# A change to a kernel

A Trainium2 kernel in Tile. Each change is traced through the code before it is run; then its result is given, and at the end why.

## The inputs

From the reference program:

~~~python
D_MODEL = 2048
BATCH = 1
SEQ = 256
DEPTH = 2
N_MIXERS = 2
N_CONF = (DEPTH + 1) // 2
N_MAMBA = DEPTH // 2
CONF_KERNEL = 31
D_FF = 4 * D_MODEL
MB_EXPAND = 2
D_INNER = MB_EXPAND * D_MODEL
MB_HEADDIM = 64
MB_HEADS = D_INNER // MB_HEADDIM
MB_GROUPS = 8
MB_HPG = MB_HEADS // MB_GROUPS
MB_STATE = 128
MB_CONV = 4
MB_CHUNK = 128
MB_CONV_CH = D_INNER + 2 * MB_GROUPS * MB_STATE
MB_IN_COLS = 2 * D_INNER + 2 * MB_GROUPS * MB_STATE + MB_HEADS
EPS = 1e-6
kernel_name = "hybrid_conformer_conv_mamba2_ssd_adaln"
_drawn_inputs = setup_inputs
def setup_inputs(seed: int = 0) -> dict:
    key = jax.random.key(seed)
    ks = jax.random.split(key, 32)
    f32 = jnp.float32
    def nrm(k, shape, scale):
        return jax.random.normal(k, shape, f32) * scale
    dt0 = jnp.exp(jax.random.uniform(ks[20], (N_MAMBA, MB_HEADS), f32, np.log(1e-3), np.log(1e-1)))
    dt_bias = dt0 + jnp.log(-jnp.expm1(-dt0))
    a_log = jnp.log(jax.random.uniform(ks[21], (N_MAMBA, MB_HEADS), f32, 1.0, 16.0))
    return {
        "x": nrm(ks[0], (BATCH, SEQ, D_MODEL), 1.0),
        "c": nrm(ks[1], (BATCH, D_MODEL), 1.0),
        "w_mod": nrm(ks[2], (DEPTH, D_MODEL, 6 * D_MODEL), 0.5 * D_MODEL ** -0.5),
        "b_mod": nrm(ks[3], (DEPTH, 6 * D_MODEL), 0.02),
        "norm_mix_g": 1.0 + nrm(ks[4], (DEPTH, D_MODEL), 0.02),
        "norm_mlp_g": 1.0 + nrm(ks[5], (DEPTH, D_MODEL), 0.02),
        "final_norm_g": 1.0 + nrm(ks[6], (D_MODEL,), 0.02),
        "cf_w_pw1": nrm(ks[7], (N_CONF, D_MODEL, 2 * D_MODEL), D_MODEL ** -0.5),
        "cf_b_pw1": nrm(ks[8], (N_CONF, 2 * D_MODEL), 0.02),
        "cf_w_dw": nrm(ks[9], (N_CONF, CONF_KERNEL, D_MODEL), CONF_KERNEL ** -0.5),
        "cf_b_dw": nrm(ks[10], (N_CONF, D_MODEL), 0.02),
        "cf_ln_g": 1.0 + nrm(ks[11], (N_CONF, D_MODEL), 0.02),
        "cf_ln_b": nrm(ks[12], (N_CONF, D_MODEL), 0.02),
        "cf_w_pw2": nrm(ks[13], (N_CONF, D_MODEL, D_MODEL), D_MODEL ** -0.5),
        "cf_b_pw2": nrm(ks[14], (N_CONF, D_MODEL), 0.02),
        "mb_w_in": nrm(ks[15], (N_MAMBA, D_MODEL, MB_IN_COLS), D_MODEL ** -0.5),
        "mb_conv_w": nrm(ks[16], (N_MAMBA, MB_CONV, MB_CONV_CH), MB_CONV ** -0.5),
        "mb_conv_b": nrm(ks[17], (N_MAMBA, MB_CONV_CH), 0.02),
        "mb_dt_bias": dt_bias,
        "mb_a_log": a_log,
        "mb_d": 1.0 + nrm(ks[18], (N_MAMBA, MB_HEADS), 0.02),
        "mb_norm_g": 1.0 + nrm(ks[19], (N_MAMBA, D_INNER), 0.02),
        "mb_w_out": nrm(ks[22], (N_MAMBA, D_INNER, D_MODEL), D_INNER ** -0.5),
        "mlp_w1": nrm(ks[23], (DEPTH, D_MODEL, D_FF), D_MODEL ** -0.5),
        "mlp_w2": nrm(ks[24], (DEPTH, D_FF, D_MODEL), D_FF ** -0.5),
    }
def setup_inputs(seed=0):
    import zlib
    import numpy as np
    out = dict(_drawn_inputs(seed))
    spreads = {}
    factors = {'norm_mix_g': 6.126,
     'norm_mlp_g': 4.384,
     'final_norm_g': 7.93,
     'cf_b_pw1': 8.0,
     'cf_b_dw': 6.936,
     'cf_ln_g': 8.0,
     'cf_ln_b': 8.0,
     'cf_b_pw2': 8.0,
     'mb_conv_b': 54.687,
     'mb_d': 64.0,
     'mb_norm_g': 64.0}
    for name, (base, spread) in spreads.items():
        noise = np.random.default_rng([zlib.crc32(name.encode()), seed]).standard_normal(out[name].shape)
        drawn = base * np.exp(spread * noise) if base else spread * noise
        out[name] = __import__('jax').numpy.asarray(drawn.astype(out[name].dtype))
    for name, factor in factors.items():
        out[name] = (out[name] * factor).astype(out[name].dtype)
    return out
~~~

## The kernel

This version passes the check below. Parts that the changes do not touch are left out, as marked.

~~~python
import numpy as np
from contextlib import ExitStack
import concourse.bass as bass
import concourse.tile as tile
from concourse import mybir
from concourse.masks import make_identity
F32 = mybir.dt.float32
F32R = mybir.dt.float32r
AF = mybir.ActivationFunctionType
ALU = mybir.AluOpType
PSUM = bass.MemoryType.PSUM
DRAM = bass.MemoryType.DRAM
P = 128
T = 256
D = 2048
NT = D // P
FF = 8192
TAPS = 31
HEADS = 64
GROUPS = 8
Q = 128
EPS = 1e-6
NEG = -1.0e30
SH1, SC1, G1, SH2, SC2, G2 = range(6)
def spread(n, slots):
    return [(i + 1) * n // slots - i * n // slots for i in range(slots)]
AHEAD, AHEAD_IN, AHEAD_OUT = 150, 200, 300
AHEAD_EMPTY = 60
AHEAD_GLU, AHEAD_CHAIN, AHEAD_NORM = 40, 400, 200
LATER = (G1, SC2, SH2, G2)
RATE_PW1 = spread(8, 20)
BETWEEN = 4, 6
RATE_PW2 = [2, 1, 1, 1] + spread(13, 12)
RATE_OPEN = spread(12, 12)
RATE_MLP = spread(80, 116) + [0] * 50
RATE_OUT = spread(24, 32)
FIRST = 3
OPEN = 3
ACT_TAPS = 24
DIAG, PE_TAPS, FEW_TAPS = 3, 15, 12
EARLY = [(0, G1, g) for g in range(4)] + [(0, s, g) for g in range(4) for s in (SC2, SH2)]
PE_GROUPS = {(0, G1, g) for g in range(4)} | {(0, SC2, 0)}
_FIELDS = [
    ("c", 16), ("b_mod", 192), ("norm_mix_g", 32), ("norm_mlp_g", 32), ("final_g", 16),
    ("b_pw1", 32), ("w_dw", 16 * TAPS), ("b_dw", 16), ("ln_g", 16), ("ln_b", 16), ("b_pw2", 16),
    ("conv_w", 48 * 4), ("conv_b", 48), ("d_skip", 32), ("norm_g", 32), ("dt_bias", 1), ("a_log", 1),
]
OFF = {}
# ... lines 49 to 52 left out
NPAR = _o
def _cols(v):
    return np.asarray(v).reshape(-1, P).T
def _tiles(w, cols=512, kt=4):
    k, n = w.shape
    return np.ascontiguousarray(
        w.reshape(k // (kt * P), kt, P, n // cols, cols).transpose(3, 0, 2, 1, 4))
# ... lines 60 to 83 left out
    wm = a["w_mod"].reshape(2, D, 6, NT, P)
# ... lines 85 to 88 left out
    diag = np.zeros((DIAG, P, PE_TAPS, P), f)
# ... lines 90 to 106 left out
OUT_SHAPE = (2, P, D)
def unlayout(o):
    return np.ascontiguousarray(o.reshape(1, T, D))
def lag(n):
    for _ in range(n):
        yield
class Trunk:
    def __init__(self, ctx, nc, tc, a):
        self.nc, self.tc, self.a = nc, tc, a
        pool = lambda n, **kw: ctx.enter_context(tc.tile_pool(name=n, **kw))
        self.one = pool("one", bufs=1)
        self.big = pool("big", bufs=1)
        self.wp = pool("wp", bufs=1)
        self.tp = pool("tp", bufs=2)
        self.mm = pool("mm", bufs=6, space=PSUM)
        self.ms = pool("ms", bufs=2, space=PSUM)
        self.dr = pool("dr", bufs=1, space=DRAM)
        self.uid = 0
        self.jobs = []
        self.todo = []
        self.ahead = AHEAD
        self.ring, self.rings = 0, ("wm", "hid", "hid")
        self.mod = {}
        self.rows_left = []
        self.prologue()
    def nm(self, s):
        self.uid += 1
        return f"{s}_{self.uid}"
    def t(self, tag, shape, dt=F32, bufs=None):
        kw = {} if bufs is None else {"bufs": bufs}
        return self.tp.tile(shape, dt, tag=tag, name=self.nm(tag), **kw)
    def b(self, tag, shape, dt=F32, bufs=4):
        return self.big.tile(shape, dt, tag=tag, name=self.nm(tag), bufs=bufs)
    def bank(self, pool, tag):
        return pool.tile([P, 512], F32, tag=tag, name=self.nm(tag))
    def col(self, field, i, n=1):
        o = OFF[field] + i
        return self.par[:, o:o + n]
    def const(self, name, shape):
        return self.one.tile(shape, F32, tag=name, name=name)
    def prologue(self):
        nc, a = self.nc, self.a
        self.h = [self.b("h", [P, 4, T]) for _ in range(4)]
        self.par = self.const("par", [P, NPAR])
        scb = self.const("scb", [P, D])
        self.scb = scb
        self.ones = self.const("ones", [P, P])
        nc.gpsimd.memset(self.ones, 1.0)
        nc.sync.dma_start(out=scb, in_=a["crow"].broadcast_to([P, D]))
        nc.scalar.dma_start(out=self.par, in_=a["par"])
        for g in range(4):
            nc.sync.dma_start(out=self.h[g], in_=a["xT"][g])
        for i in range(2):
            v = scb[:, i * 1024:(i + 1) * 1024]
            nc.scalar.activation(out=v, in_=v, func=AF.Silu)
        self.scol = self.const("scol", [P, NT])
        nc.scalar.activation(out=self.scol, in_=self.col("c", 0, NT), func=AF.Silu)
        self.ident = self.const("ident", [P, P])
        make_identity(nc, self.ident)
        self.mask = self.const("mask", [P, Q])
        nc.gpsimd.memset(self.mask, 0.0)
        nc.gpsimd.affine_select(out=self.mask, in_=self.mask, pattern=[[1, Q]],
                                compare_op=ALU.is_ge, fill=NEG, base=0, channel_multiplier=-1)
        self.eps = self.const("eps", [P, 1])
        nc.gpsimd.memset(self.eps, EPS)
        self.sel = self.t("bT", [P, T], bufs=1)[:, :P]
        nc.gpsimd.memset(self.sel, 0.0)
        for t in range(4):
            nc.gpsimd.memset(self.sel[32 * t:32 * t + 1, :], 1.0)
    def mod_tile(self, layer, seg, kg):
        key = (layer, seg, kg)
        if key not in self.mod:
            self.mod[key] = self.one.tile([P, 4], F32, tag=f"mod{layer}{seg}{kg}",
                                          name=f"mod{layer}{seg}{kg}")
        return self.mod[key]
    def gemv(self, layer, seg, ct, halves=False):
        nc = self.nc
        self.ring += 1
        tag = self.rings[self.ring % len(self.rings)]
        w = self.b(tag, [P, D], bufs=4 if tag == "hid" else 2)
        self.stream(w, self.a["wmT"][layer, seg, ct])
        g, i = divmod(ct, 4)
        m = self.mod_tile(layer, seg, g)
        if (layer, seg, g) in PE_GROUPS:
            if i == 0:
                self.row_sums = self.bank(self.mm, "mm")
            for t in range(4):
                kt = 4 * i + t
                self.pe = nc.tensor.matmul(
                    self.row_sums[32 * t:32 * t + 32, :], lhsT=self.scol[:, kt:kt + 1].broadcast_to([P, 32]),
                    rhs=w[:, t * 512:(t + 1) * 512], start=i == 0, stop=i == 3, skip_group_check=True).ins
            if i == 3:
                row = self.t("t2", [P, 512], bufs=3)
                nc.scalar.copy(out=row, in_=self.row_sums)
                self.rows_left.append((row, m, layer, seg, g))
                if len(self.rows_left) > 1:
                    self.columns()
            return
        nc.vector.scalar_tensor_tensor(out=w, in0=w, scalar=1.0, in1=self.scb, op0=ALU.mult,
                                       op1=ALU.mult, accum_out=m[:, i:i + 1])
        if halves and i == 1:
            self.mod_done(layer, seg, g, 0, 2)
        elif i == 3:
            self.mod_done(layer, seg, g, 2 if halves else 0, 4)
    def columns(self):
        nc = self.nc
        row, m, layer, seg, g = self.rows_left.pop(0)
        ps = self.bank(self.mm, "mm")
        with self.tc.issue_after(self.pe):
            for j in range(4):
                nc.tensor.matmul(ps[:, j:j + 1], lhsT=row[:, j * P:(j + 1) * P], rhs=self.sel[:, :1],
                                 start=j == 0, stop=True, skip_group_check=True)
        nc.scalar.copy(out=m, in_=ps[:, :4])
        self.mod_done(layer, seg, g)
    def mod_done(self, layer, seg, kg, i0=0, i1=4):
        nc = self.nc
        m = self.mod_tile(layer, seg, kg)[:, i0:i1]
        n = i1 - i0
        nc.gpsimd.tensor_tensor(out=m, in0=m, in1=self.col("b_mod", (layer * 6 + seg) * NT + 4 * kg + i0, n),
                                op=ALU.add)
        if seg in (SC1, SC2):
            g = "norm_mix_g" if seg == SC1 else "norm_mlp_g"
            nc.gpsimd.tensor_scalar(out=m, in0=m, scalar1=1.0, scalar2=1.0, op0=ALU.add, op1=ALU.mult)
            nc.gpsimd.tensor_tensor(out=m, in0=m, in1=self.col(g, layer * NT + 4 * kg + i0, n), op=ALU.mult)
    def queue_mod(self, layer, *segs):
        self.jobs += [(layer, s, ct) for s in segs for ct in range(NT)]
    def pump(self, n):
        for _ in range(n):
            if self.jobs:
                self.gemv(*self.jobs.pop(0))
    def need(self, layer, *segs, kg=3):
        while any(j[0] == layer and j[1] in segs and j[2] < 4 * kg + 4 for j in self.jobs):
            self.pump(1)
    def stream(self, dst, src):
        self.tc.keep_in_program_order(self.nc.sync.dma_start(out=dst, in_=src))
    def load_w(self, src):
        w = self.wp.tile([P, 4, 512], F32, tag="w32", name=self.nm("w32"), bufs=3)
        self.stream(w, src)
        return w
    def split_w(self, w):
        nc = self.nc
        out = []
        for i in range(2):
            s = slice(2 * i, 2 * i + 2)
            wh = self.wp.tile([P, 2, 512], F32R, tag="wh", name=self.nm("wh"), bufs=3)
            wl = self.wp.tile([P, 2, 512], F32R, tag="wl", name=self.nm("wl"), bufs=3)
            nc.scalar.copy(out=wh, in_=w[:, s, :])
            nc.vector.tensor_tensor(out=wl, in0=w[:, s, :], in1=wh.bitcast(F32), op=ALU.subtract)
            out.append((wh, wl))
        return out
    def products(self, bank, w, x, k, t, cs, single, start, stop):
        def mm(out, lhsT, rhs, **kw):
            self.pe = self.nc.tensor.matmul(out, lhsT=lhsT, rhs=rhs, skip_group_check=True, **kw).ins
        wh, wl = w
        if single:
            mm(bank, wh[:, k, cs], x[:, t, :T], start=start, stop=False)
            mm(bank, wh[:, k, cs], x[:, t, T:], start=False, stop=False)
            mm(bank, wl[:, k, cs], x[:, t, :T], start=False, stop=stop)
        else:
            mm(bank, wh[:, k, cs], x[:, t, :], start=start, stop=False)
            mm(bank[:, T:], wl[:, k, cs], x[:, t, :T], start=False, stop=stop)
    def block(self, src, rhs, evac, pump=None, single=False, ahead=None):
        banks = [self.bank(self.mm, "mm") for _ in range(4)]
        if single:
            banks = [v[:, :T] for v in banks]
        for g in range(4):
            w = self.load_w(src[g])
            if pump:
                self.pump(pump(g))
            with self.tc.high_priority(self.ahead if ahead is None else ahead):
                parts = self.split_w(w)
            for i, hl in enumerate(parts):
                for j in range(4):
                    cs = slice(j * P, (j + 1) * P)
                    for k in range(2):
                        t = 2 * i + k
                        self.products(banks[j], hl, rhs[g], k, t, cs, single, g == 0 and t == 0, g == 3 and t == 3)
                    if g == 3 and i == 1:
                        evac(j, [banks[j]] if single else [banks[j][:, T:], banks[j][:, :T]])
                    if j % 2:
                        self.step()
    def block_t(self, src, rhs, evac):
        banks = [self.bank(self.mm, "mm") for _ in range(2)]
        mm = self.nc.tensor.matmul
# ... lines 291 to 315 left out
    def outer(self, srcs, make, evac, pump):
        banks = [[self.bank(self.mm, "mm") for _ in range(2)] for _ in srcs]
        for g in range(4):
            x = make(g)
            for b, src in enumerate(srcs):
                w = self.load_w(src[g])
                with self.tc.issue_after(self.split):
                    self.pump(pump(g))
                with self.tc.high_priority(self.ahead if g or b else 0):
                    parts = self.split_w(w)
                for i, hl in enumerate(parts):
                    for j in (0, 2, 1, 3):
                        o = banks[b][j % 2][:, (j // 2) * T:(j // 2 + 1) * T]
                        for k in range(2):
                            t = 2 * i + k
                            self.products(o, hl, x, k, t, slice(j * P, (j + 1) * P), True,
                                          g == 0 and t == 0 and j < 2, g == 3 and t == 3)
                        if g == 3 and i == 1 and j >= 2:
                            for q in (j - 2, j):
                                evac(b, q, [banks[b][j - 2][:, (q // 2) * T:(q // 2 + 1) * T]])
    def total(self, parts):
        if len(parts) == 1:
            return parts[0]
        s = self.t("lo", [P, T], bufs=2)
        self.nc.scalar.copy(out=s, in_=parts[0])
        self.nc.vector.tensor_add(s, parts[1], s)
        return s
    def split_x(self, dst, t, src, bias=None):
        nc = self.nc
        hi, lo = dst[:, t, :T], dst[:, t, T:]
        if bias is None:
            nc.scalar.copy(out=hi, in_=src)
            ins = nc.vector.tensor_tensor(out=lo, in0=src, in1=hi.bitcast(F32), op=ALU.subtract)
        else:
            nc.scalar.activation(out=hi, in_=src, func=AF.Identity, bias=bias)
            ins = nc.vector.scalar_tensor_tensor(out=lo, in0=src, scalar=bias, in1=hi.bitcast(F32),
                                                 op0=ALU.add, op1=ALU.subtract)
        return ins.ins
    def rstd_bcast(self, sums, n):
        nc = self.nc
        ps = self.bank(self.ms, "ms")[:, :T]
        for i, s in enumerate(sums):
            nc.tensor.matmul(ps, lhsT=self.ones, rhs=s, start=i == 0, stop=i == len(sums) - 1)
        r = self.t("t2", [P, T], bufs=3)
        nc.scalar.activation(out=r, in_=ps, func=AF.Sqrt, scale=1.0 / n, bias=self.eps)
        nc.vector.reciprocal(r, r)
        return r
    def rstd_cols(self, sums, n):
        nc = self.nc
        ps = self.bank(self.ms, "ms")
        for i, s in enumerate(sums):
            for q in range(2):
                nc.tensor.matmul(ps[:, q:q + 1], lhsT=s[:, q * P:(q + 1) * P], rhs=self.ones[:, :1],
                                 start=i == 0 and q == 0, stop=i == len(sums) - 1, skip_group_check=True)
        r = self.t("rcol", [P, 2])
        nc.scalar.activation(out=r, in_=ps[:, :2], func=AF.Sqrt, scale=1.0 / n, bias=self.eps)
        nc.vector.reciprocal(r, r)
        return r
    def spread(self, r):
        nc = self.nc
        dg = self.t("diag", [P, 2, P], bufs=1)
        ps = self.bank(self.ms, "ms")
        for q in range(2):
            nc.vector.tensor_scalar_mul(out=dg[:, q, :], in0=self.ident, scalar1=r[:, q:q + 1])
            nc.tensor.matmul(ps[:, q * P:(q + 1) * P], lhsT=self.ones, rhs=dg[:, q, :], start=True, stop=True)
        return ps[:, :T]
    def square_sum(self, sums, src, fold=True):
        nc = self.nc
        if len(sums) == 2 and fold:
            nc.vector.tensor_add(sums[0], sums[0], sums[1])
            sums = sums[:1]
        sq = self.t("sq" if sums else "ssum", [P, T], bufs=4 if sums else 1)
        nc.scalar.activation(out=sq, in_=src, func=AF.Square)
        return sums + [sq]
    def modulate(self, r, layer, sc, sh, g):
        ug = self.b("u", [P, 4, 2 * T], F32R)
        for t in range(4):
            m = self.t("nrm", [P, T], bufs=2)
            self.nc.vector.scalar_tensor_tensor(
                out=m, in0=self.h[g][:, t, :], scalar=self.mod_tile(layer, sc, g)[:, t:t + 1],
                in1=r, op0=ALU.mult, op1=ALU.mult)
            self.split = self.split_x(ug, t, m, self.mod_tile(layer, sh, g)[:, t:t + 1])
        return ug
    def conformer(self):
        nc, a = self.nc, self.a
        ss = []
        for g in range(4):
            sq = self.b("acc", [P, 4, T], bufs=5)
            for t in range(4):
                nc.scalar.activation(out=sq[:, t, :], in_=self.h[g][:, t, :], func=AF.Square)
                ss.append(sq[:, t, :])
        r = self.rstd_bcast(ss, D)
        room = [self.b("u", [P, 8 * T]) for _ in range(4)]
        u = [v[:, :4 * T].rearrange("p (k t) -> p k t", k=4) for v in room]
        W = T + TAPS - 1
# ... lines 411 to 413 left out
        dd = [self.b("acc", [P, 4, T], bufs=5) for _ in range(4)]
        st = {"m0": None, "sq": [], "sums": None}
        def vectors(g, t0, t1):
            for t in range(t0, t1):
                m = self.t("nrm", [P, T], bufs=2)
                nc.vector.scalar_tensor_tensor(
                    out=m, in0=self.h[g][:, t, :], scalar=self.mod_tile(0, SC1, g)[:, t:t + 1],
                    in1=r, op0=ALU.mult, op1=ALU.mult)
                nc.scalar.activation(out=u[g][:, t, :], in_=m, func=AF.Identity,
                                     bias=self.mod_tile(0, SH1, g)[:, t:t + 1])
        def glu(ct, bank):
            with self.tc.high_priority(AHEAD_GLU):
                sg = self.t("a", [P, T], bufs=3)
# ... lines 427 to 430 left out
        def conv(ct):
            vp = vpad[ct % 12]
            few = ct >= NT - DIAG
            k0, k1 = (PE_TAPS, PE_TAPS + FEW_TAPS) if few else (0, ACT_TAPS)
            def products(p4, k):
                for q in range(4):
                    nc.scalar.activation(out=p4[:, q, :], in_=vp[:, k + q:k + q + T], func=AF.Identity,
                                         scale=self.col("w_dw", ct * TAPS + k + q),
                                         bias=self.col("b_dw", ct) if k + q == k0 else 0.0)
                return p4
            four = lambda tag: self.wp.tile([P, 4, T], F32, tag=tag, name=self.nm("taps"), bufs=3)
            if few:
                i = ct - (NT - DIAG)
                part = (self.bank(self.mm, "mm") if i else self.bank(self.ms, "ms"))[:, :T]
                with self.tc.issue_after(self.pe):
                    for k in range(PE_TAPS):
                        nc.tensor.matmul(part, lhsT=diag[i][:, k, :], rhs=vp[:, k:k + T], start=k == 0,
                                         stop=k == PE_TAPS - 1)
            wide = products(four("wh"), k0)
            for k in range(k0 + 4, k1, 4):
                nc.vector.tensor_add(wide, wide, products(four("wl"), k))
            for k in range(k1, TAPS):
                o = wide[:, k % 4, :]
                nc.vector.scalar_tensor_tensor(out=o, in0=vp[:, k:k + T], scalar=self.col("w_dw", ct * TAPS + k),
                                               in1=o, op0=ALU.mult, op1=ALU.add)
            if few:
                nc.vector.tensor_add(wide[:, 0, :], part, wide[:, 0, :])
            nc.vector.tensor_add(wide[:, :2, :], wide[:, :2, :], wide[:, 2:, :])
            y = wide[:, 0, :]
            nc.vector.tensor_add(y, y, wide[:, 1, :])
            return y
        def close(ct, y):
            d = dd[ct // 4][:, ct % 4, :]
            if ct == 0:
                ps = self.bank(self.ms, "ms")
                with self.tc.issue_after(self.pe):
                    nc.tensor.matmul(ps[:, :T], lhsT=self.ones, rhs=y, start=True, stop=True)
                st["m0"] = self.t("ssum", [P, T], bufs=1)
                nc.scalar.mul(out=st["m0"], in_=ps[:, :T], mul=1.0 / P)
            nc.vector.tensor_sub(d, y, st["m0"])
            tag = (("sq", 4), ("lo", 2), ("nrm", 2))[0 if ct // 4 % 2 == 0 else 1 + ct % 2]
            sq = self.t(tag[0], [P, T], bufs=tag[1])
            nc.scalar.activation(out=sq, in_=d, func=AF.Square)
            st["sq"].append((d, sq))
        def moments(g):
            if g == 0:
                st["sums"] = self.bank(self.ms, "ms")
            with self.tc.issue_after(self.pe):
                for e in range(2):
                    for j in range(4):
                        nc.tensor.matmul(st["sums"][32 * j:32 * j + 32, e * T:(e + 1) * T], lhsT=self.ones[:, :32],
                                         rhs=st["sq"][4 * g + j][e], start=g == 0 and e == 0, stop=g == 2,
                                         skip_group_check=True)
        def native(blocks, done, pump=None, hook=None):
            banks = [[self.bank(self.mm, "mm") for _ in range(2)] for _ in blocks]
            ws = [None] * len(blocks)
            def load(i, g):
                ws[i] = self.load_w(a["pw1"][blocks[i], g])
            def products(i, g, t0, t1):
                b, w = blocks[i], ws[i]
                order = [(j, t) for t in range(t0, t1) for j in range(4)] if g == 0 else [
                    (j, t) for j in (0, 2, 1, 3) for t in range(t0, t1)]
                for j, t in order:
                    o = banks[i][j % 2][:, (j // 2) * T:(j // 2 + 1) * T]
                    self.pe = nc.tensor.matmul(o, lhsT=w[:, t, j * P:(j + 1) * P], rhs=u[g][:, t, :],
                                               start=g == 0 and t == 0 and j < 2, stop=g == 3 and t == 3,
                                               skip_group_check=True).ins
                    if g == 3 and t == 3 and j >= 2:
                        done(2 * b + j - 2, banks[i][j - 2])
            if len(blocks) == 1:
                for g in range(4):
                    if hook and g == 2:
                        hook()
                    load(0, g)
                    self.pump(pump(g))
                    products(0, g, 0, 4)
                return
            vec = lambda n: [self.gemv(0, s, 4 * n[0] + n[1], halves=n[0] == 3) for s in (SC1, SH1)]
            for t in range(4):
                vec((0, t))
            vectors(0, 0, 4)
            for g in range(3):
                for i in range(3):
                    load(i, g)
                    products(i, g, 0, 4)
                    if i < 2:
                        vec((g + 1, i))
                if g < 2:
                    for t in (2, 3):
                        vec((g + 1, t))
                    vectors(g + 1, 0, 4)
            vectors(3, 0, 2)
            for i in range(3):
                if i:
                    vec((3, 1 + i))
                load(i, 3)
                products(i, 3, 0, 2)
            vectors(3, 2, 4)
            for i in range(3):
                products(i, 3, 2, 4)
        native(list(range(FIRST)), glu)
        self.jobs += [(l, s, 4 * g + i) for l, s, g in EARLY for i in range(4)]
        rate = iter(RATE_PW1)
        pump = lambda g: next(rate)
        y = conv(0)
        native([FIRST], glu, pump=pump, hook=lambda: close(0, y))
        ct = 1
        for b in range(FIRST + 1, 8):
            for _ in range(3):
                close(ct, conv(ct))
                ct += 1
            if b >= 6:
                moments(b - 6)
            if b == 7:
                self.rings = ("wm",)
                diag = []
                for i in range(DIAG):
                    diag.append(self.b("hid", [P, PE_TAPS, P]))
                    self.stream(diag[i], a["diag"][i])
            native([b], glu, pump=pump)
        with self.tc.issue_after(st["gate"]):
            nc.scalar.activation(out=self.t("rcol", [P, 2])[:, :1], in_=self.eps, func=AF.Sqrt)
        self.pump(BETWEEN[0])
        close(ct, conv(ct))
        ct += 1
        moments(2)
        rows = self.t("t2", [P, 2 * T], bufs=3)
        nc.scalar.copy(out=rows, in_=st["sums"])
        ps = self.bank(self.mm, "mm")
        with self.tc.issue_after(self.pe):
            nc.tensor.matmul(ps, lhsT=self.sel, rhs=rows, start=True, stop=False, skip_group_check=True)
        while ct < NT:
            close(ct, conv(ct))
            ct += 1
        with self.tc.high_priority(AHEAD_CHAIN):
            for i in range(12, NT):
                for e in range(2):
                    self.pe = nc.tensor.matmul(ps[:, e * T:(e + 1) * T], lhsT=self.ones, rhs=st["sq"][i][e], start=False,
                                               stop=i == NT - 1, skip_group_check=True).ins
            mean, var, msq = (self.t("a", [P, T], bufs=3) for _ in range(3))
            nc.vector.tensor_scalar_mul(out=mean, in0=ps[:, :T], scalar1=1.0 / D)
# ... lines 572 to 579 left out
        for g in range(4):
            with self.tc.high_priority(AHEAD_CHAIN if g == 0 else AHEAD_NORM):
# ... lines 582 to 585 left out
                for t in range(4):
                    ct, d = 4 * g + t, dd[g][:, t, :]
                    if not g:
                        nc.vector.tensor_sub(d, d, mean)
                        nc.vector.tensor_mul(d, d, var)
                    nc.scalar.activation(out=d, in_=d, func=AF.Silu, scale=self.col("ln_g", ct),
                                         bias=self.col("ln_b", ct))
                    last = self.split_x(vg, t, d)
                v.append(vg)
        self.rings = ("wm", "hid", "hid")
        with self.tc.issue_after(self.pe):
            self.pump(BETWEEN[1])
        rate = iter(RATE_PW2)
        def pump(g):
            n = next(rate)
            if g == 2:
                while self.rows_left:
                    self.columns()
            with self.tc.issue_after(last):
                self.pump(n)
            return 0
        st = {"ss": []}
        gate = lambda b: self.mod_tile(0, G1, b)
        for b in range(4):
            self.need(0, G1, kg=b)
            gb = self.t("gb", [P, 4], bufs=2)
            nc.gpsimd.tensor_tensor(out=gb, in0=gate(b), in1=self.col("b_pw2", 4 * b, 4), op=ALU.mult)
            for j in range(4):
                hj = self.h[b][:, j, :]
                nc.scalar.activation(out=hj, in_=hj, func=AF.Identity, bias=gb[:, j:j + 1])
            self.block(a["pw2"][b], v, self.into_h(st, b, gate), pump=pump, single=True)
        return st["ss"]
    def into_h(self, st, b, gate, after=None):
        nc = self.nc
        g = lambda j: gate(b)[:, j:j + 1]
        h = lambda j: self.h[b][:, j, :]
        if "acc" in st:
            for j in range(4):
                nc.vector.scalar_tensor_tensor(out=h(j), in0=st["acc"][b][:, j, :], scalar=g(j), in1=h(j),
                                               op0=ALU.mult, op1=ALU.add)
        def evac(j, parts):
            for v in parts:
                nc.vector.scalar_tensor_tensor(out=h(j), in0=v, scalar=g(j), in1=h(j), op0=ALU.mult, op1=ALU.add)
            st["ss"] = self.square_sum(st["ss"], h(j), fold=b < 3 or j < 2)
            if after:
                after(4 * b + j, h(j))
        return evac
    def into_acc(self, st, b, first):
        nc = self.nc
        def evac(j, parts):
            if first and j == 0:
                st["acc"][b] = self.b("acc", [P, 4, T], bufs=5)
            o = st["acc"][b][:, j, :]
            for i, v in enumerate(parts):
                if first and i == 0:
                    nc.scalar.copy(out=o, in_=v)
                else:
                    nc.vector.tensor_add(o, v, o)
        return evac
    def mlp(self, layer, ss, pump=None, after=None, first=None):
        nc, a = self.nc, self.a
        r = self.rstd_bcast(ss, D)
        u = []
        st = {"acc": [None] * 4, "ss": []}
        gate = lambda b: self.mod_tile(layer, G2, b)
        self.sq_row = self.t("mom", [P, 2, 4], bufs=1)
        def make(g):
            self.need(layer, SC2, SH2, kg=g)
            u.append(self.modulate(r, layer, SC2, SH2, g))
            return u[g]
        for c in range(4):
            hid = [None] * 4
            def act(b, j, parts):
                if hid[b] is None:
                    self.rings = ("wm",)
                    hid[b] = self.b("hid", [P, 4, 2 * T], F32R)
                s = self.total(parts)
                q = self.t("a", [P, T], bufs=3)
# ... lines 664 to 715 left out
    def into_rows(self, b, last):
        nc = self.nc
        def evac(q, bank):
            h = self.ht[q][:, b * 512:(b + 1) * 512]
            v = self.t("t2", [P, 512], bufs=3)
            nc.vector.tensor_mul(v, bank, self.gate_row[b])
            if not last:
                nc.gpsimd.tensor_tensor(out=h, in0=h, in1=v, op=ALU.add)
                return
            nc.vector.tensor_add(h, h, v)
            nc.scalar.activation(out=v, in_=h, func=AF.Square, accum_out=self.sq_row[:, q, b:b + 1])
            nc.vector.tensor_mul(h, h, self.fg_row[b])
        return evac
    def mamba(self, ss):
        nc, a = self.nc, self.a
        self.need(1, SC1, SH1)
        r = self.rstd_bcast(ss, D)
        u = [self.modulate(r, 1, SC1, SH1, g) for g in range(4)]
        self.time_steps(u)
        self.xpad = [self.one.tile([P, 3 + T], F32, tag=f"xpad{i}", name=f"xpad{i}") for i in range(5)]
        for v in self.xpad:
            nc.gpsimd.memset(v[:, :3], 0.0)
        self.nxp = 0
        self.out_hl = [None] * 8
        self.late = [None] * 8
        state, conv = {}, []
        def item(i, parts):
            g, k = divmod(i, 10)
            cur = state.setdefault(g, {})
# ... lines 745 to 782 left out
        self.ahead = AHEAD_IN
# ... lines 784 to 787 left out
        self.ahead = AHEAD_OUT
        st = {"acc": [None] * 4, "ss": []}
        gate = lambda b: self.mod_tile(1, G1, b)
        rate = iter(RATE_OUT)
        pump = lambda g: next(rate)
# ... lines 793 to 800 left out
        self.ahead = AHEAD
        return st["ss"]
    def time_steps(self, u):
        nc, a = self.nc, self.a
        H = HEADS
        w = self.wp.tile([P, NT, P], F32, tag="w32", name=self.nm("w32"), bufs=3)
        self.stream(w, a["wdt"])
        bank = self.bank(self.mm, "mm")
        for i in range(2):
            s8 = slice(8 * i, 8 * i + 8)
            wh = self.wp.tile([P, 8, P], F32R, tag="wh", name=self.nm("wh"), bufs=3)
            wl = self.wp.tile([P, 8, P], F32R, tag="wl", name=self.nm("wl"), bufs=3)
# ... lines 813 to 822 left out
        slots = iter(range(8))
# ... lines 824 to 831 left out
        na = self.one.tile([H, 1], F32, tag="na", name="na")
# ... lines 833 to 860 left out
        self.ac_d = self.dr.tile([H, T], F32, tag="ac_d", name="ac_d")
        self.eac_d = self.dr.tile([H, Q], F32, tag="eac_d", name="eac_d")
        nc.gpsimd.dma_start(out=self.ac_d, in_=ac)
        nc.gpsimd.dma_start(out=self.eac_d, in_=eac)
        ps = self.bank(self.ms, "ms")
        for i, src in enumerate((dt[:, :Q], dt[:, Q:], wend, ac[:, :Q], ac[:, Q:])):
            nc.tensor.transpose(ps[:, i * H:(i + 1) * H], src, self.ident[:H, :H])
        self.rows = self.one.tile([P, 3, H], F32, tag="rows", name="rows")
        nc.vector.tensor_copy(out=self.rows, in_=ps[:, :3 * H].rearrange("p (a h) -> p a h", a=3))
        self.nac = self.one.tile([P, 2, H], F32, tag="nac", name="nac")
# ... lines 871 to 881 left out
        nc.scalar.copy(out=cbs, in_=cb[:, :T])
# ... lines 883 to 886 left out
        nc.scalar.copy(out=c["brow"], in_=br[:, :P])
# ... lines 888 to 908 left out
        row = lambda i: (self.rows[:, i, h0:h0 + 8].rearrange("p (h o) -> p h o", o=1)
                         .broadcast_to([P, 8, 64]))
# ... lines 911 to 926 left out
        nc.scalar.copy(out=state, in_=sp)
# ... lines 928 to 985 left out
        ss = self.conformer()
        self.queue_mod(0, G2)
        self.queue_mod(1, SC1, SH1, *LATER)
        rate, first = iter(RATE_MLP), iter(RATE_OPEN)
        ss = self.mlp(0, ss, pump=lambda g: next(rate), first=lambda g: next(first))
        ss = self.mamba(ss)
        self.mlp(1, ss, pump=lambda g: 1)
# ... lines 993 to 1004 left out
def build(nc, tc, a, out):
    with ExitStack() as ctx:
        Trunk(ctx, nc, tc, a).run(out)
def kernel(**inputs):
# ... lines 1009 to 1013 left out
    a = {n: nc.dram_tensor(n, v.shape, mybir.dt.from_np(v.dtype), kind="ExternalInput").ap()
         for n, v in arrays.items()}
    out = nc.dram_tensor("out", OUT_SHAPE, F32, kind="ExternalOutput").ap()
# ... lines 1017 to 1021 left out
~~~

## The check

Each version is built for the chip and then run in the instruction-level simulator with its race detector on. The run must end, and the outputs must be finite and agree with the reference within bounds. A version can fail by a data race, a semaphore race, a deadlock, NaN or inf, wrong values, a read of memory that it has not written, or a refusal by the build. The simulator fills memory that was never written with NaN and refuses most reads of bytes that still belong to an earlier tile. Tile gives a tile its slot at its first write; tiles of one tag take their slots in the order in which the code first writes them, while other ready work may be reordered; a deadlock over slots is found when the kernel is built.

## Change 1, to the kernel above

~~~diff
--- before.py
+++ after.py
@@ -1,5 +1,5 @@
 import numpy as np
-from contextlib import ExitStack
+from contextlib import ExitStack, nullcontext
 import concourse.bass as bass
 import concourse.tile as tile
 from concourse import mybir
@@ -28,18 +28,21 @@
 AHEAD_EMPTY = 60
 AHEAD_GLU, AHEAD_CHAIN, AHEAD_NORM = 40, 400, 200
 LATER = (G1, SC2, SH2, G2)
-RATE_PW1 = spread(8, 20)
-BETWEEN = 4, 6
-RATE_PW2 = [2, 1, 1, 1] + spread(13, 12)
-RATE_OPEN = spread(12, 12)
+RATE_PW1 = spread(12, 20)
+BETWEEN = 6
+RATE_PW2 = [1, 1, 1, 1, 1, 1, 1, 1, 1, 1, 2, 1, 2, 1, 0, 0]
+CHANGE = (0, SC2, 2)
+RATE_OPEN = [1, 0, 1, 2, 2, 1, 1, 1, 1, 0, 1, 1]
 RATE_MLP = spread(80, 116) + [0] * 50
 RATE_OUT = spread(24, 32)
 FIRST = 3
 OPEN = 3
 ACT_TAPS = 24
-DIAG, PE_TAPS, FEW_TAPS = 3, 15, 12
-EARLY = [(0, G1, g) for g in range(4)] + [(0, s, g) for g in range(4) for s in (SC2, SH2)]
-PE_GROUPS = {(0, G1, g) for g in range(4)} | {(0, SC2, 0)}
+DIAG, PE_TAPS, FEW_TAPS = 2, 13, 12
+EARLY = [(0, G1, g) for g in range(4)] + [
+    (0, SC2, 0), (0, SH2, 0), (0, SC2, 1), (0, SH2, 1), (0, SH2, 2), CHANGE, (0, SH2, 3), (0, SC2, 3)]
+PE_GROUPS = {(0, G1, g) for g in range(4)} | {(0, SC2, 0), CHANGE, (0, SH2, 3)}
+WAIT = 3
 _FIELDS = [
     ("c", 16), ("b_mod", 192), ("norm_mix_g", 32), ("norm_mlp_g", 32), ("final_g", 16),
     ("b_pw1", 32), ("w_dw", 16 * TAPS), ("b_dw", 16), ("ln_g", 16), ("ln_b", 16), ("b_pw2", 16),
@@ -128,6 +131,7 @@
         self.ring, self.rings = 0, ("wm", "hid", "hid")
         self.mod = {}
         self.rows_left = []
+        self.act = None
         self.prologue()
     def nm(self, s):
         self.uid += 1
@@ -152,13 +156,15 @@
         self.scb = scb
         self.ones = self.const("ones", [P, P])
         nc.gpsimd.memset(self.ones, 1.0)
-        nc.sync.dma_start(out=scb, in_=a["crow"].broadcast_to([P, D]))
+        row = self.b("wm", [1, D], bufs=2)
+        nc.sync.dma_start(out=row, in_=a["crow"])
         nc.scalar.dma_start(out=self.par, in_=a["par"])
         for g in range(4):
             nc.sync.dma_start(out=self.h[g], in_=a["xT"][g])
-        for i in range(2):
-            v = scb[:, i * 1024:(i + 1) * 1024]
-            nc.scalar.activation(out=v, in_=v, func=AF.Silu)
+        for i in range(4):
+            ps = self.bank(self.mm, "mm")
+            nc.tensor.matmul(ps, lhsT=self.ones[:1, :], rhs=row[:, i * 512:(i + 1) * 512], start=True, stop=True)
+            nc.scalar.activation(out=scb[:, i * 512:(i + 1) * 512], in_=ps, func=AF.Silu)
         self.scol = self.const("scol", [P, NT])
         nc.scalar.activation(out=self.scol, in_=self.col("c", 0, NT), func=AF.Silu)
         self.ident = self.const("ident", [P, P])
@@ -179,7 +185,7 @@
             self.mod[key] = self.one.tile([P, 4], F32, tag=f"mod{layer}{seg}{kg}",
                                           name=f"mod{layer}{seg}{kg}")
         return self.mod[key]
-    def gemv(self, layer, seg, ct, halves=False):
+    def gemv(self, layer, seg, ct, parts=((0, 4),)):
         nc = self.nc
         self.ring += 1
         tag = self.rings[self.ring % len(self.rings)]
@@ -197,20 +203,18 @@
                     rhs=w[:, t * 512:(t + 1) * 512], start=i == 0, stop=i == 3, skip_group_check=True).ins
             if i == 3:
                 row = self.t("t2", [P, 512], bufs=3)
-                nc.scalar.copy(out=row, in_=self.row_sums)
-                self.rows_left.append((row, m, layer, seg, g))
-                if len(self.rows_left) > 1:
-                    self.columns()
+                with self.tc.issue_after(self.act) if self.act else nullcontext():
+                    nc.scalar.copy(out=row, in_=self.row_sums)
+                self.rows_left.append([row, m, layer, seg, g, 0])
             return
         nc.vector.scalar_tensor_tensor(out=w, in0=w, scalar=1.0, in1=self.scb, op0=ALU.mult,
                                        op1=ALU.mult, accum_out=m[:, i:i + 1])
-        if halves and i == 1:
-            self.mod_done(layer, seg, g, 0, 2)
-        elif i == 3:
-            self.mod_done(layer, seg, g, 2 if halves else 0, 4)
+        for i0, i1 in parts:
+            if i + 1 == i1:
+                self.mod_done(layer, seg, g, i0, i1)
     def columns(self):
         nc = self.nc
-        row, m, layer, seg, g = self.rows_left.pop(0)
+        row, m, layer, seg, g, _ = self.rows_left.pop(0)
         ps = self.bank(self.mm, "mm")
         with self.tc.issue_after(self.pe):
             for j in range(4):
@@ -234,9 +238,18 @@
         for _ in range(n):
             if self.jobs:
                 self.gemv(*self.jobs.pop(0))
+        for v in self.rows_left:
+            v[-1] += 1
+        if self.rows_left and self.rows_left[0][-1] > WAIT:
+            self.columns()
     def need(self, layer, *segs, kg=3):
         while any(j[0] == layer and j[1] in segs and j[2] < 4 * kg + 4 for j in self.jobs):
             self.pump(1)
+        while any(v[2] == layer and v[3] in segs and v[4] <= kg for v in self.rows_left):
+            self.columns()
+    def first(self, layer, seg, g):
+        take = lambda j: j[0] == layer and j[1] == seg and j[2] // 4 == g
+        self.jobs = [j for j in self.jobs if take(j)] + [j for j in self.jobs if not take(j)]
     def stream(self, dst, src):
         self.tc.keep_in_program_order(self.nc.sync.dma_start(out=dst, in_=src))
     def load_w(self, src):
@@ -265,16 +278,17 @@
         else:
             mm(bank, wh[:, k, cs], x[:, t, :], start=start, stop=False)
             mm(bank[:, T:], wl[:, k, cs], x[:, t, :T], start=False, stop=stop)
-    def block(self, src, rhs, evac, pump=None, single=False, ahead=None):
+    def block(self, src, rhs, evac, pump=None, single=False, ahead=None, there=()):
         banks = [self.bank(self.mm, "mm") for _ in range(4)]
         if single:
             banks = [v[:, :T] for v in banks]
         for g in range(4):
-            w = self.load_w(src[g])
+            w, parts = there[g] if g < len(there) else (self.load_w(src[g]), None)
             if pump:
                 self.pump(pump(g))
-            with self.tc.high_priority(self.ahead if ahead is None else ahead):
-                parts = self.split_w(w)
+            if parts is None:
+                with self.tc.high_priority(self.ahead if ahead is None else ahead):
+                    parts = self.split_w(w)
             for i, hl in enumerate(parts):
                 for j in range(4):
                     cs = slice(j * P, (j + 1) * P)
@@ -321,7 +335,7 @@
                 w = self.load_w(src[g])
                 with self.tc.issue_after(self.split):
                     self.pump(pump(g))
-                with self.tc.high_priority(self.ahead if g or b else 0):
+                with self.tc.high_priority(self.ahead):
                     parts = self.split_w(w)
                 for i, hl in enumerate(parts):
                     for j in (0, 2, 1, 3):
@@ -344,22 +358,22 @@
         nc = self.nc
         hi, lo = dst[:, t, :T], dst[:, t, T:]
         if bias is None:
-            nc.scalar.copy(out=hi, in_=src)
+            self.hi = nc.scalar.copy(out=hi, in_=src).ins
             ins = nc.vector.tensor_tensor(out=lo, in0=src, in1=hi.bitcast(F32), op=ALU.subtract)
         else:
-            nc.scalar.activation(out=hi, in_=src, func=AF.Identity, bias=bias)
+            self.hi = nc.scalar.activation(out=hi, in_=src, func=AF.Identity, bias=bias).ins
             ins = nc.vector.scalar_tensor_tensor(out=lo, in0=src, scalar=bias, in1=hi.bitcast(F32),
                                                  op0=ALU.add, op1=ALU.subtract)
         return ins.ins
     def rstd_bcast(self, sums, n):
         nc = self.nc
+        r = self.rstd_cols(sums, n)
+        dg = self.t("diag", [P, 2, P], bufs=1)
+        nc.vector.tensor_tensor(out=dg, in0=self.ident.rearrange("p (o k) -> p o k", o=1).broadcast_to([P, 2, P]),
+                                in1=r.rearrange("p (q o) -> p q o", o=1).broadcast_to([P, 2, P]), op=ALU.mult)
         ps = self.bank(self.ms, "ms")[:, :T]
-        for i, s in enumerate(sums):
-            nc.tensor.matmul(ps, lhsT=self.ones, rhs=s, start=i == 0, stop=i == len(sums) - 1)
-        r = self.t("t2", [P, T], bufs=3)
-        nc.scalar.activation(out=r, in_=ps, func=AF.Sqrt, scale=1.0 / n, bias=self.eps)
-        nc.vector.reciprocal(r, r)
-        return r
+        nc.tensor.matmul(ps, lhsT=self.ones, rhs=dg.rearrange("p q k -> p (q k)"), start=True, stop=True)
+        return ps
     def rstd_cols(self, sums, n):
         nc = self.nc
         ps = self.bank(self.ms, "ms")
@@ -404,7 +418,12 @@
             for t in range(4):
                 nc.scalar.activation(out=sq[:, t, :], in_=self.h[g][:, t, :], func=AF.Square)
                 ss.append(sq[:, t, :])
-        r = self.rstd_bcast(ss, D)
+        ps = self.bank(self.ms, "ms")[:, :T]
+        for i, v in enumerate(ss):
+            nc.tensor.matmul(ps, lhsT=self.ones, rhs=v, start=i == 0, stop=i == NT - 1)
+        r = self.t("t2", [P, T], bufs=3)
+        nc.scalar.activation(out=r, in_=ps, func=AF.Sqrt, scale=1.0 / D, bias=self.eps)
+        nc.vector.reciprocal(r, r)
         room = [self.b("u", [P, 8 * T]) for _ in range(4)]
         u = [v[:, :4 * T].rearrange("p (k t) -> p k t", k=4) for v in room]
         W = T + TAPS - 1
@@ -505,29 +524,32 @@
                     self.pump(pump(g))
                     products(0, g, 0, 4)
                 return
-            vec = lambda n: [self.gemv(0, s, 4 * n[0] + n[1], halves=n[0] == 3) for s in (SC1, SH1)]
+            def vec(g, t):
+                for s in (SC1, SH1):
+                    self.gemv(0, s, 4 * g + t, ((0, 2), (2, 3), (3, 4)) if g == 3 else ((0, 4),))
             for t in range(4):
-                vec((0, t))
+                vec(0, t)
             vectors(0, 0, 4)
             for g in range(3):
                 for i in range(3):
                     load(i, g)
                     products(i, g, 0, 4)
                     if i < 2:
-                        vec((g + 1, i))
+                        vec(g + 1, i)
                 if g < 2:
                     for t in (2, 3):
-                        vec((g + 1, t))
+                        vec(g + 1, t)
                     vectors(g + 1, 0, 4)
             vectors(3, 0, 2)
+            vec(3, 2)
+            vectors(3, 2, 3)
             for i in range(3):
-                if i:
-                    vec((3, 1 + i))
                 load(i, 3)
-                products(i, 3, 0, 2)
-            vectors(3, 2, 4)
-            for i in range(3):
-                products(i, 3, 2, 4)
+            vec(3, 3)
+            vectors(3, 3, 4)
+            for t0, t1 in ((0, 2), (2, 3), (3, 4)):
+                for i in range(3):
+                    products(i, 3, t0, t1)
         native(list(range(FIRST)), glu)
         self.jobs += [(l, s, 4 * g + i) for l, s, g in EARLY for i in range(4)]
         rate = iter(RATE_PW1)
@@ -542,7 +564,7 @@
             if b >= 6:
                 moments(b - 6)
             if b == 7:
-                self.rings = ("wm",)
+                self.rings = ("wm", "hid")
                 diag = []
                 for i in range(DIAG):
                     diag.append(self.b("hid", [P, PE_TAPS, P]))
@@ -550,18 +572,19 @@
             native([b], glu, pump=pump)
         with self.tc.issue_after(st["gate"]):
             nc.scalar.activation(out=self.t("rcol", [P, 2])[:, :1], in_=self.eps, func=AF.Sqrt)
-        self.pump(BETWEEN[0])
-        close(ct, conv(ct))
-        ct += 1
         moments(2)
-        rows = self.t("t2", [P, 2 * T], bufs=3)
-        nc.scalar.copy(out=rows, in_=st["sums"])
+        while ct < NT:
+            close(ct, conv(ct))
+            ct += 1
+            if ct == NT - 1:
+                rows = self.t("t2", [P, 2 * T], bufs=3)
+                nc.scalar.copy(out=rows, in_=st["sums"])
         ps = self.bank(self.mm, "mm")
         with self.tc.issue_after(self.pe):
             nc.tensor.matmul(ps, lhsT=self.sel, rhs=rows, start=True, stop=False, skip_group_check=True)
-        while ct < NT:
-            close(ct, conv(ct))
-            ct += 1
+        there = [(self.load_w(a["pw2"][0, g]), None) for g in range(3)]
+        with self.tc.high_priority(AHEAD):
+            there[0] = there[0][0], self.split_w(there[0][0])
         with self.tc.high_priority(AHEAD_CHAIN):
             for i in range(12, NT):
                 for e in range(2):
@@ -588,21 +611,21 @@
                     if not g:
                         nc.vector.tensor_sub(d, d, mean)
                         nc.vector.tensor_mul(d, d, var)
-                    nc.scalar.activation(out=d, in_=d, func=AF.Silu, scale=self.col("ln_g", ct),
-                                         bias=self.col("ln_b", ct))
+                    silu = nc.scalar.activation(out=d, in_=d, func=AF.Silu, scale=self.col("ln_g", ct),
+                                                bias=self.col("ln_b", ct)).ins
                     last = self.split_x(vg, t, d)
+                if g == 0:
+                    self.act = self.hi
                 v.append(vg)
+        with self.tc.issue_after(silu):
+            nc.scalar.activation(out=self.t("rcol", [P, 2])[:, :1], in_=self.eps, func=AF.Sqrt)
+        with self.tc.issue_after(self.pe):
+            self.pump(BETWEEN)
         self.rings = ("wm", "hid", "hid")
-        with self.tc.issue_after(self.pe):
-            self.pump(BETWEEN[1])
         rate = iter(RATE_PW2)
         def pump(g):
-            n = next(rate)
-            if g == 2:
-                while self.rows_left:
-                    self.columns()
             with self.tc.issue_after(last):
-                self.pump(n)
+                self.pump(next(rate))
             return 0
         st = {"ss": []}
         gate = lambda b: self.mod_tile(0, G1, b)
@@ -610,10 +633,14 @@
             self.need(0, G1, kg=b)
             gb = self.t("gb", [P, 4], bufs=2)
             nc.gpsimd.tensor_tensor(out=gb, in0=gate(b), in1=self.col("b_pw2", 4 * b, 4), op=ALU.mult)
-            for j in range(4):
-                hj = self.h[b][:, j, :]
-                nc.scalar.activation(out=hj, in_=hj, func=AF.Identity, bias=gb[:, j:j + 1])
-            self.block(a["pw2"][b], v, self.into_h(st, b, gate), pump=pump, single=True)
+            with self.tc.issue_after(self.act):
+                for j in range(4):
+                    hj = self.h[b][:, j, :]
+                    nc.scalar.activation(out=hj, in_=hj, func=AF.Identity, bias=gb[:, j:j + 1])
+            self.block(a["pw2"][b], v, self.into_h(st, b, gate), pump=pump, single=True, there=() if b else there)
+        self.first(*CHANGE)
+        with self.tc.issue_after(self.pe):
+            self.pump(4)
         return st["ss"]
     def into_h(self, st, b, gate, after=None):
         nc = self.nc
@@ -624,9 +651,10 @@
                 nc.vector.scalar_tensor_tensor(out=h(j), in0=st["acc"][b][:, j, :], scalar=g(j), in1=h(j),
                                                op0=ALU.mult, op1=ALU.add)
         def evac(j, parts):
-            for v in parts:
-                nc.vector.scalar_tensor_tensor(out=h(j), in0=v, scalar=g(j), in1=h(j), op0=ALU.mult, op1=ALU.add)
-            st["ss"] = self.square_sum(st["ss"], h(j), fold=b < 3 or j < 2)
+            with self.tc.high_priority(AHEAD_CHAIN if b == 3 else 0):
+                for v in parts:
+                    nc.vector.scalar_tensor_tensor(out=h(j), in0=v, scalar=g(j), in1=h(j), op0=ALU.mult, op1=ALU.add)
+                st["ss"] = self.square_sum(st["ss"], h(j), fold=b < 3 or j < 2)
             if after:
                 after(4 * b + j, h(j))
         return evac
@@ -644,14 +672,16 @@
         return evac
     def mlp(self, layer, ss, pump=None, after=None, first=None):
         nc, a = self.nc, self.a
-        r = self.rstd_bcast(ss, D)
+        with self.tc.high_priority(AHEAD_CHAIN):
+            r = self.rstd_bcast(ss, D)
         u = []
         st = {"acc": [None] * 4, "ss": []}
         gate = lambda b: self.mod_tile(layer, G2, b)
         self.sq_row = self.t("mom", [P, 2, 4], bufs=1)
         def make(g):
             self.need(layer, SC2, SH2, kg=g)
-            u.append(self.modulate(r, layer, SC2, SH2, g))
+            with self.tc.high_priority(0 if g else AHEAD_CHAIN):
+                u.append(self.modulate(r, layer, SC2, SH2, g))
             return u[g]
         for c in range(4):
             hid = [None] * 4
@@ -729,8 +759,12 @@
     def mamba(self, ss):
         nc, a = self.nc, self.a
         self.need(1, SC1, SH1)
-        r = self.rstd_bcast(ss, D)
-        u = [self.modulate(r, 1, SC1, SH1, g) for g in range(4)]
+        u = []
+        with self.tc.high_priority(AHEAD_CHAIN):
+            r = self.rstd_bcast(ss, D)
+        for g in range(4):
+            with self.tc.high_priority(0 if g else AHEAD_CHAIN):
+                u.append(self.modulate(r, 1, SC1, SH1, g))
         self.time_steps(u)
         self.xpad = [self.one.tile([P, 3 + T], F32, tag=f"xpad{i}", name=f"xpad{i}") for i in range(5)]
         for v in self.xpad:
~~~

### Trace

1. Diff, in order.
 - Imports and constants: `nullcontext`, new rates, `BETWEEN = 6`, `CHANGE = (0, SC2, 2)`, DIAG 2, PE_TAPS 13, a reordered `EARLY`, `PE_GROUPS` gaining `CHANGE` and `(0, SH2, 3)`, `WAIT = 3`.
 - Prologue: a [1, D] `row` in tag "wm", four K=1 matmuls into "mm" banks, Silu from PSUM into `scb`.
 - `gemv`, `columns`, `pump`, `need`, `first`: `parts`, aged `rows_left`, delayed `columns`.
 - `block`: `there`. `outer`: priority. `split_x`: keeps `self.hi`.
 - `rstd_bcast`: columns, diagonal, then a result left in an "ms" bank.
 - `conformer`: inlined rstd, reordered `vec`/`vectors`/`products`, later `rows`, preloaded pw2 tiles, a Sqrt warm-up, `issue_after(self.act)`, a final `first(*CHANGE)` and `pump(4)`.
 - `into_h`, `mlp`, `mamba`: priorities.

2. Prologue. Is `row` legal as a matmul operand? `lhsT=self.ones[:1, :]` is [1,128] and `rhs=row[:, ...512]` is [1,512], so the output is [128,512], exactly one bank. `ones` is memset earlier, and `row` is written by the DMA. Multiplying by 1.0 replicates it. The four "mm" tiles are each freed by their Silu. Closed.

3. Taps with PE_TAPS 13. For ct 14 and 15, PE covers k 0..12. `k0, k1` are 13, 25, so ACT covers 13..24 in three fours, and the vector loop covers 25..30: 13+12+6 = 31. The bias is added at k+q = 13. `diag[i]` is used for i = 0, 1 and two are loaded. The array's filling is left out. Closed on the printed lines.

4. Moments. By b = 7, ct 0..12 are closed, so `moments(2)` reads sq 8..11, all written. `rows` copies `st["sums"]` once ct reaches 15, after its last matmul. "ms" then holds sums plus conv(14)'s `part`: two of two slots. Closed.

5. `vec(3, t)`. Parts (0,2), (2,3), (3,4) finish at i = 1, 2, 3. `vectors(3, 0, 2)` follows vec(3,0) and vec(3,1); `vectors(3, 2, 3)` follows vec(3,2); `vectors(3, 3, 4)` follows vec(3,3). The three `load(i, 3)` take the three w32 slots, which the g = 2 products release. The g = 3 products run t 0-2, 2-3, 3-4 and call `done` only at t == 3. No column is read before it is written.

6. New `rstd_bcast`. r[p,q] is the value for token q*128+p; `dg` = ident × r, and ones.T @ dg puts r[k,q] at column q*128+k, the right order. In `rstd_cols` only the first matmul has start; the second column finds cleared bits and overwrites, as the Trainium skill's PSUM page describes. `modulate` on VectorE then has `in0` in SBUF and `in1` in PSUM: one PSUM tensor input, which is legal by that page.

7. `there`. Three w32 tiles are loaded; `there[0]` is split early into two wh and two wl of three slots each. The load for g = 3 needs a slot that `there[0]`'s split frees. Nothing printed between takes wh or wl. Closed.

8. Jobs, counted. Indices: G1 0..15, (SC2,0) 16..19, (SH2,0) 20..23, (SC2,1) 24..27, (SH2,1) 28..31, (SH2,2) 32..35, CHANGE 36..39, (SH2,3) 40..43, (SC2,3) 44..47. `RATE_PW1` pops 12 over five blocks of four; `BETWEEN` pops 6; `RATE_PW2` pops ten ones plus 2+1+2+1 = 16. That makes 34. `need(0, G1, kg=b)` pops nothing, since G1 is over at 16. `first(*CHANGE)` plus `pump(4)` pops CHANGE. Left: (SH2,2) i = 2, 3, then all of (SH2,3), then (SC2,3), ten jobs, followed by the queued G2.

9. "t2" pressure. Row (G1,2) is written at the last PW1 pump, then `rows`, then row (G1,3): three slots. (G1,2) ages to 4 in the first pw2 step, so `columns` releases it before the (SC2,0) row is written. That fits.

10. "mm" banks inside the first `outer`. How many are held? The call is in left-out lines of `mlp`, but the counts fix it: `RATE_OPEN` has 12 entries, `OPEN = 3`, and `RATE_MLP` has 116 live entries, which is 128 block steps minus 12. So there are three srcs over four g. `banks = [[self.bank(self.mm, "mm") for _ in range(2)] for _ in srcs]` gives 6 tiles, and the pool has `bufs=6`.

11. First trip, g = 0. Pump 1 at b = 0 runs (SH2,2) i = 2; products first write banks[0]. Pump 0 at b = 1; banks[1]. At b = 2 pump 1 runs (SH2,2) i = 3, and CHANGE's row, age 1 after `pump(4)`, has reached 4 > WAIT. `columns` takes the fifth "mm" slot and frees it after its copy. Then banks[2] is written. CHANGE fits, and all six slots are now held.

12. Next trip, g = 1, b = 0: pump 2 pops (SH2,3) i = 0, 1. `(0, SH2, 3)` is in `PE_GROUPS`, so i == 0 runs `self.row_sums = self.bank(self.mm, "mm")` and its matmul is a seventh "mm" tile's first write. Could a slot be free? Outer's banks are read only by `evac`, under `if g == 3 and i == 1`, so none is released earlier. Could that matmul go before banks[2]? First writes of one tag keep code order, so no.

13. Does g = 3 depend on it? `make(3)` runs `need(0, SC2, SH2, kg=3)`, and `modulate` reads `self.mod_tile(layer, sh, g)` for (SH2,3). That tile comes from `columns`, whose row is the copy of `row_sums`. So: row_sums waits for a bank, the bank waits for the g = 3 products, these wait for x from `make(3)`, which waits for row_sums. The cycle closes. Before the change all PE groups were G1 and (SC2,0), finished ahead of `outer`.

14. Remaining places. `issue_after(self.act)` points at an earlier instruction. The Sqrt warm-up writes an unread `rcol`. The `mamba` and `into_h` changes are priorities over the same data. None adds a fault.

15. Weighing: the one fault is the slot cycle over six "mm" banks, independent of timing, and slot deadlocks are found at build. The forecast is a deadlock there.

Verdict before the run: it deadlocks (chance of passing: 4 in 100).

### Result

The version deadlocked.

~~~text
DeadlockException: Deadlock detected!
Tile mm_473_3402 (needed by I-3403, InstMatmult from kernel.py::201) is waiting for a slot of tag 'mm' of pool 'mm' (bufs=6); all of that tag's slots are held by mm_437_3167, mm_438_3168, mm_439_3169, mm_440_3170, mm_441_3171, mm_442_3172.
Tile nrm_520_3822 (needed by I-3823, InstTensorScalarPtr from kernel.py::408) is waiting for a slot of tag 'nrm' of pool 'tp' (bufs=2); all of that tag's slots are held by nrm_518_3814, nrm_519_3818.
Tile wh_536_3919 (needed by I-3921, InstTensorCopy from kernel.py::266) is waiting for a slot of tag 'wh' of pool 'wp' (bufs=3); all of that tag's slots are held by wh_523_3832, wh_525_3836, wh_534_3915.
Tile wm_544_3994 (needed by I-3995, InstDMACopy from kernel.py::254) is waiting for a slot of tag 'wm' of pool 'big' (bufs=2); all of that tag's slots are held by wm_480_3471, wm_533_3911.
If the tiles on a line above must be live at the same time, raise bufs= for their tag or give some of them another tag.
  line 1051, in kernel: with _tile.TileContext(nc) as tc:
~~~

## Trying a fix

Steps 12 and 13 found this fault. The first line's mm_473_3402, needed at kernel.py::201, is `row_sums` of `(0, SH2, 3)`. The holders mm_437_3167 to mm_442_3172 are the six tiles of `outer`. The entry in `PE_GROUPS` set it off; this group must need no bank.

~~~diff
--- before.py
+++ after.py
@@ -42,5 +42,5 @@
 EARLY = [(0, G1, g) for g in range(4)] + [
     (0, SC2, 0), (0, SH2, 0), (0, SC2, 1), (0, SH2, 1), (0, SH2, 2), CHANGE, (0, SH2, 3), (0, SC2, 3)]
-PE_GROUPS = {(0, G1, g) for g in range(4)} | {(0, SC2, 0), CHANGE, (0, SH2, 3)}
+PE_GROUPS = {(0, G1, g) for g in range(4)} | {(0, SC2, 0), CHANGE}
 WAIT = 3
 _FIELDS = [
~~~

The four jobs of `(0, SH2, 3)` now take the VectorE path of `gemv`, which writes `m` through `accum_out` and holds no "mm" bank. Only CHANGE's `columns` remains in the opening trip, ahead of banks[2]. `RATE_OPEN` pops 3, 5 and 2 of the ten leftover jobs before g = 3, plus one queued job, so `make(3)` finds its columns. Job counts and tile totals stay. The risk is a later fault in left-out lines, above all over "ms", where `r` now lives. Chance of passing: 85 in 100.

The patched version passed the check.

The run confirms that the build, the race detector and the values accept the version; it was not run on a chip. The patch cures the cycle and gives up the TensorE sums of `(0, SH2, 3)`. "must need no bank" is too strong: it must need no "mm" bank while `outer` holds all six, and jobs popped before `outer` could keep theirs. "3, 5 and 2", "plus one queued job" is false: `RATE_OPEN` pops 2, 5 and 3, none queued. "tile totals stay" is false: two banks and a "t2" row go.

## Why change 1 failed

A tag's slot is released only after the last access to the tile in it, and a later tile of that tag waits for a release when all of that tag's slots are held. The message and the code both bear this out. In the original kernel only G1 and `(0, SC2, 0)` used TensorE sums, and both finished before `outer` took its banks, so no job inside the loop asked for one.

On a chip. The build stops while the instructions are being ordered, so no program exists and nothing reaches a chip.

The trace in hindsight. The forecast of the trace was right, and steps 10 to 13 decided it.

Step 9 holds, for a reason it does not spell out. In pw2 the inner `pump` calls `self.pump(next(rate))` and returns 0, and `block` then calls `self.pump(0)`, so each step ages the rows twice. (G1,2) is at age 1 after the last PW1 pump, 2 after `BETWEEN`, then 3 and 4 within the first pw2 step. `columns` therefore runs before the second step pops job 19 and takes the (SC2,0) row.

Step 10 infers three srcs, as the call is left out; the six holders in the message settle it. Step 3 leaves the filling of the diag array unseen; the patched version, which keeps those lines, passed.

To carry over. When a change lets a job inside a loop take a slot of a tag that the loop's own tiles can fill, count the slots held at the job's first write. Check whether anything that must run before the loop releases those slots needs the job's result.
